# A change to a kernel

A Trainium2 kernel in raw Bass. Each change is traced through the code before it is run; then its result is given, and at the end why.

## The inputs

From the reference program:

~~~python
D_MODEL = 1024
BATCH = 1
SEQ = 256
DEPTH = 2
N_A_LAYERS = DEPTH // 2
N_B_LAYERS = DEPTH - N_A_LAYERS
QB = 128
DA_HEAD_DIM = 64
DA_HEADS = D_MODEL // (2 * DA_HEAD_DIM)
DA_QK = DA_HEADS * 2 * DA_HEAD_DIM
DA_V = DA_HEADS * 2 * DA_HEAD_DIM
DA_IN = 2 * DA_QK + DA_V + DA_V
LAMBDA_INIT = tuple(0.8 - 0.6 * math.exp(-0.3 * l) for l in range(N_A_LAYERS))
SB_HEAD_DIM = 64
SB_HEADS = D_MODEL // SB_HEAD_DIM
SB_W = SB_HEADS * SB_HEAD_DIM
SB_IN = SB_W + SB_W
ROPE_THETA = 500000.0
ROT_DIM = DA_HEAD_DIM // 4
RMS_EPS = 1e-6
N_AB_LAYERS = (DEPTH + 1) // 2
N_C_LAYERS = DEPTH // 2
M_HEADS = 4
M_QK_DIM = 64
M_V_DIM = 128
M_CHUNK = 64
GATE_SOFTCAP = 15.0
G_HEADS = 4
G_K_DIM = 128
G_V_DIM = 128
G_CHUNK = 64
SHORT_CONV = 4
C_HEADS = 8
C_K_DIM = D_MODEL // C_HEADS
C_V_DIM = D_MODEL // C_HEADS
C_CHUNK = 32
D_FF = 2816
FFN_CONV = 3
EPS = 1e-6
M_QK = M_HEADS * M_QK_DIM
M_V = M_HEADS * M_V_DIM
G_QK = G_HEADS * G_K_DIM
G_V = G_HEADS * G_V_DIM
def setup_inputs(seed=0):
    out = dict(first_inputs(seed))
    for name, value in second_inputs(seed + 1).items():
        if name != "x":
            out[name + "_2"] = value
    return out
def setup_inputs(seed=0):
    import zlib
    import numpy as np
    out = dict(_drawn_inputs(seed))
    spreads = {}
    factors = {'a_q_norm': 3.567,
     'a_k_norm': 3.083,
     'a_lk2': 8.0,
     'a_subln': 2.781,
     'kv_norm': 4.094,
     'b_norm': 3.904,
     'norm_gains_2': 3.275,
     'ab_m_norm_2': 8.0,
     'ab_g_a_log_2': 8.0,
     'ab_g_dt_bias_2': 3.098,
     'ab_g_norm_2': 8.0,
     'c_lb_logits_2': 8.0,
     'c_norm_2': 8.0,
     'ffn_conv_b_2': 8.0}
    for name, (base, spread) in spreads.items():
        noise = np.random.default_rng([zlib.crc32(name.encode()), seed]).standard_normal(out[name].shape)
        drawn = base * np.exp(spread * noise) if base else spread * noise
        out[name] = __import__('jax').numpy.asarray(drawn.astype(out[name].dtype))
    for name, factor in factors.items():
        out[name] = (out[name] * factor).astype(out[name].dtype)
    return out
~~~

## The kernel

This version passes the check below. Parts that the changes do not touch are left out, as marked.

~~~python
import itertools
import math
import numpy as np
import concourse.bass as bass
from concourse import mybir
F32 = mybir.dt.float32
F32R = mybir.dt.float32r
I32 = mybir.dt.int32
ALU = mybir.AluOpType
ACT = mybir.ActivationFunctionType
AX = mybir.AxisListType
P = 128
D = 1024
S = 256
ST = S // P
KT = D // P
NC = 512
EPS = 1e-6
DA_HEADS, DA_DIM = 8, 64
# ... lines 20 to 24 left out
ROPE_THETA, ROT = 500000.0, 16
# ... lines 26 to 29 left out
PK = 2
PIECE = PK * NC
RAW, SPLIT, AHEAD = 4, 4, 2
SCR = 13312
# ... lines 34 to 60 left out
def constant_table():
# ... lines 62 to 78 left out
    half = ROT // 2
# ... lines 80 to 136 left out
def weight_pieces(a):
    pieces = []
    def quarter(w, col, i):
        pieces.append(w[i * PK * P:(i + 1) * PK * P, col:col + NC].reshape(PK, P, NC).transpose(1, 0, 2))
    def chunks(w, first, n):
        for c in range(n):
            for i in range(4):
                quarter(w, first + c * NC, i)
    def out(w, order=A_OUT):
        for c, i in order:
            quarter(w, c * NC, i)
# ... lines 148 to 158 left out
    for c in (0, 2, 1, 3, 4, 5, 6, 7):
        chunks(wa, c * NC, 1)
# ... lines 161 to 166 left out
    for c in (1, 0, 2):
        chunks(wab, AB_GQKV + c * NC, 1)
# ... lines 169 to 180 left out
    slots, last = [], [-1] * (SPLIT + 2)
# ... lines 182 to 186 left out
        last[best] = i
# ... lines 188 to 193 left out
class Engine:
    def __init__(self, nc, queue, name):
        self.queue, self.done, self.value = queue, nc.alloc_semaphore(f"{name}_done"), {}
# ... lines 197 to 199 left out
    def mark(self, *step):
        self.count += 1
        if step:
            self.value[step] = self.count
        return 1
    def also(self, *step):
        self.value[step] = self.count
    def wait_ge(self, other, *step):
        value = other.value.get(step, 1)
        if self.met.get(other.done.name, 0) < value:
            self.met[other.done.name] = value
            self.q.wait_ge(other.done, value)
def build(nc, a, out):
# ... lines 213 to 217 left out
    def sb(name, *shape, dt=F32):
        return nc.alloc_sbuf_tensor(name, [P, *shape], dt)
    raw = [sb(f"raw{i}", PIECE) for i in range(RAW)]
    w_hi = [sb(f"w_hi{i}", PIECE, dt=F32R) for i in range(SPLIT)]
    w_lo = [sb(f"w_lo{i}", PIECE, dt=F32R) for i in range(SPLIT)]
    x_res = sb("x_res", ST, D)
    normed = sb("normed", ST, D)
    big_at = nc.sbuf_base
    big = sb("big", 4 * ST * D)
    feat_at = nc.sbuf_base
    feat = sb("feat", 16, S)
    for i in range(2):
        for at, split in ((0, w_hi), (1, w_lo)):
            split.append(nc.alloc_sbuf_tensor_at(f"w_early{at}{i}", [P, PIECE], F32R,
                                                 offset=feat_at + 4 * PIECE * (2 * i + at)))
    scr_at = nc.sbuf_base
    scr = sb("scr", SCR)
    def over_scr(name, at, *shape):
        return nc.alloc_sbuf_tensor_at(name, [P, *shape], F32R, offset=scr_at + 4 * at)
    def over_big(name, at, *shape):
# ... lines 238 to 243 stand in the diff
    const = sb("const", N_CONST)
    first = sb("first", N_FIRST)
    cols = sb("cols", 6 * P)
    post_gain = sb("post_gain", D)[:, :]
    par = sb("par", N_PAR)
    small = sb("small", 1024)
    gate_w = sb("gate_w", KT, 16)
    psum = nc.alloc_psum_tensor("psum", [P, 8, NC], F32)
    def c_(name, lo=0, hi=None):
        at, n = CONST[name]
        return const[:, at + lo:at + (n if hi is None else hi)]
# ... lines 255 to 257 left out
    def view(buf, at, *dims):
        n = 1
        for d in dims:
            n *= d
        v = buf[:, at:at + n]
        if len(dims) == 1:
            return v
        names = "abcd"[:len(dims)]
        return v.rearrange(f"p ({' '.join(names)}) -> p {' '.join(names)}",
                           **{m: d for m, d in zip(names[1:], dims[1:])})
# ... lines 268 to 278 left out
    def blk(j):
        return slice((j % 2) * P, (j % 2 + 1) * P)
# ... lines 281 to 292 left out
    def act_hi():
# ... lines 294 to 298 left out
        if held_before[i] is not None:
            act.wait_ge(pe, "used", held_before[i])
        if i in feat_free:
            act.wait_ge(pe, *feat_free[i])
        act.q.activation(w_hi[slot[i]][:, :], raw[i % RAW][:, :], ACT.Copy).then_inc(act.done, act.mark("hi", i))
# ... lines 304 to 306 left out
    def dve_lo():
# ... lines 308 to 311 left out
        dve.wait_ge(act, "hi", i)
        dve.q.tensor_tensor(w_lo[slot[i]][:, :], raw[i % RAW][:, :], w_hi[slot[i]][:, :].bitcast(F32),
# ... lines 314 to 317 left out
    def pe_take():
        i = pe.turn
        pe.turn += 1
        pe.wait_ge(act, "hi", i)
        return i, slot[i]
    def pe_lo(i):
        pe.wait_ge(dve, "lo", i)
    def mm(o, lhs, rhs, start=True, stop=True, loose=False):
        kw = {"skip_group_check": True} if loose else {}
        return pe.q.matmul(o, lhs, rhs, start=start, stop=stop, **kw)
# ... lines 328 to 334 left out
    EV = ("ev0", "ev")
    def by_bank(steps):
# ... lines 337 to 339 left out
        return [(e, "ev0", name, c)], [(e, "ev", name, c)]
    def pe_quarter(name, c, i, kind, src_t, u, pair, free=(), free1=(), first=False, between=None):
        banks = [2 * pair, 2 * pair + 1]
        n, s = pe_take()
        hi, lo = (view(w[s], 0, PK, NC) for w in (w_hi, w_lo))
        u_high, u_low = src_t
        if not first:
            pe.wait_ge(dve, u, "lo", i)
        if i == 0:
            for step in free:
                pe.wait_ge(*step)
        for b in range(2):
            if b == 1 and between:
                between()
            if i == 0 and b == 1:
                for step in free1:
                    pe.wait_ge(*step)
            ts, fs = slice(b * P, (b + 1) * P), [(f, slice(f * P, (f + 1) * P)) for f in (2 * b, 2 * b + 1)]
            for kk in range(PK):
                k = i * PK + kk
                if kind == "tokens":
                    mm(psum[:, banks[b], :], u_high[:, k, ts], hi[:, kk, :], k == 0, False, True)
                    mm(psum[:, banks[b], :], u_low[:, k, ts], hi[:, kk, :], False, False, True)
                else:
                    if first:
                        pe.wait_ge(dve, u, "lo", i, kk)
                    for f, cols_of in fs:
                        o = psum[:, banks[b], (f % 2) * S:(f % 2 + 1) * S]
                        mm(o, hi[:, kk, cols_of], u_high[:, k, :], k == 0 and f % 2 == 0, False, True)
                        mm(o, hi[:, kk, cols_of], u_low[:, k, :], False, False, True)
            if b == 0:
                pe_lo(n)
            for kk in range(PK):
                k = i * PK + kk
                if kind == "tokens":
                    last = mm(psum[:, banks[b], :], u_high[:, k, ts], lo[:, kk, :], False, k == KT - 1, True)
                else:
                    for f, cols_of in fs:
                        last = mm(psum[:, banks[b], (f % 2) * S:(f % 2 + 1) * S], lo[:, kk, cols_of], u_high[:, k, :], False,
                                  k == KT - 1, True)
            if b == 1:
                last.then_inc(pe.done, pe.mark("used", n))
            elif i == KT // PK - 1:
                last.then_inc(pe.done, pe.mark("half0", name, c))
        if i == KT // PK - 1:
            pe.also("half1", name, c)
    def pe_chunk(name, c, kind, src_t, u, pair, free=()):
        for i in range(4):
            pe_quarter(name, c, i, kind, src_t, u, pair, free)
    def token_products(n, i, t, src_t, bank):
        hi, lo = (view(w[slot[n]], 0, PK, NC) for w in (w_hi, w_lo))
        (u_high, u_low), ts = src_t, slice(t * P, (t + 1) * P)
        for kk in range(PK):
# ... lines 393 to 397 left out
        for kk in range(PK):
# ... lines 399 to 401 left out
    def act_token_half(name, c, dst, pair, norm=None):
        act.wait_ge(pe, "half0", name, c)
        scale = 1.0
# ... lines 405 to 407 left out
        act.q.activation(dst[:, 0], psum[:, 2 * pair, :], ACT.Copy, scale=scale).then_inc(
            act.done, act.mark("ev", name, c))
    def dve_token_half(name, c, dst, pair, norm=None):
        dve.wait_ge(pe, "half1", name, c)
# ... lines 412 to 415 left out
        else:
            dve.q.tensor_copy(dst[:, 1], psum[:, 2 * pair + 1, :]).then_inc(dve.done, dve.mark("ev", name, c))
    def act_feature_half(name, c, dst, pair, scale=1.0):
        act.wait_ge(pe, "half0", name, c)
        act.q.activation(dst[:, 0:2, :], psum[:, 2 * pair, :].rearrange("p (f t) -> p f t", f=2), ACT.Copy,
                         scale=scale).then_inc(act.done, act.mark("ev", name, c))
    def dve_feature_half(name, c, dst, pair, scale=1.0):
        dve.wait_ge(pe, "half1", name, c)
        dve.q.tensor_scalar(dst[:, 2:4, :], psum[:, 2 * pair + 1, :].rearrange("p (f t) -> p f t", f=2), scale, None,
                            ALU.mult).then_inc(dve.done, dve.mark("ev", name, c))
# ... lines 426 to 430 left out
        act.q.activation(dst, sums, ACT.Ln, scale=1.0 / n, bias=eps).then_inc(act.done, act.mark("ln", *step))
        act.wait_ge(act, "ln", *step)
        act.q.activation(dst, dst, ACT.Exp, scale=-0.5).then_inc(act.done, act.mark("rstd", *step))
# ... lines 434 to 448 left out
    rms_row = view(rms_buf, S, S)
    def pe_rms_row(name, bank, *free):
        for step in free:
# ... lines 452 to 455 left out
        last.then_inc(pe.done, pe.mark("rms_row", name))
    def dve_rms_row(name, bank):
        dve.wait_ge(pe, "rms_row", name)
        dve.q.tensor_copy(rms_row, psum[:, bank, 0:S]).then_inc(dve.done, dve.mark("rms_row", name))
    def dve_feature_rms(name, c, dst, pair, scale, norm, banks=range(2)):
        dve.wait_ge(dve, "rms_row", norm)
        for b in banks:
            dve.wait_ge(pe, f"half{b}", name, c)
            dve.q.scalar_tensor_tensor(dst[:, 2 * b:2 * b + 2, :],
                                       psum[:, 2 * pair + b, :].rearrange("p (f t) -> p f t", f=2), scale,
                                       rms_row.unsqueeze(1).broadcast_to([P, 2, S]), ALU.mult, ALU.mult).then_inc(
                dve.done, dve.mark(EV[b], name, c))
    def pe_feature(name, src, kk, ready, bank=None):
        b = 4 + kk if bank is None else bank
        for step in ready:
# ... lines 471 to 484 left out
    def act_first_features(name, dst, gain):
        act.wait_ge(pe, "turned", name, 0)
        for k in range(2):
            act.q.activation(dst[0][:, k, :], x_turned(k), ACT.Copy, scale=gain(k)).then_inc(
                act.done, act.mark("hi", name, 0, k))
    def dve_first_features(name, dst, gain):
        for k in range(2):
            dve.wait_ge(act, "hi", name, 0, k)
# ... lines 493 to 495 left out
    def act_feature(name, kk, dsts, turned=None, bank=None):
        b = 4 + kk if bank is None else bank
        act.wait_ge(pe, "turned", turned or name, kk)
        for (hi, lo), gain in dsts:
# ... lines 500 to 502 left out
        last.then_inc(act.done, act.mark("hi", name, kk))
    def dve_feature(name, kk, dsts, bank=None):
        b = 4 + kk if bank is None else bank
        dve.wait_ge(act, "hi", name, kk)
        for (hi, lo), gain in dsts:
# ... lines 508 to 516 left out
        for kk in range(KT // 2):
            pe_feature(name, src, kk, ready(kk) + free(kk))
    def act_features(name, dsts):
        for kk in range(KT // 2):
            act_feature(name, kk, dsts)
    def dve_features(name, dsts):
        for kk in range(KT // 2):
# ... lines 524 to 530 left out
        for step in ready:
# ... lines 532 to 536 left out
    def dve_head_norm(name, dst, o, gates, heads, sq, ready):
        sums, rstd = head_sums[name], head_rstd[name]
        for step in ready:
# ... lines 540 to 542 left out
        for t in range(ST):
            dve.wait_ge(act, "square", name, t)
            dve.q.tensor_reduce(sums[:, t, :], sq[:, t], AX.X, ALU.add).then_inc(dve.done, dve.mark("sums", name, t))
# ... lines 546 to 550 left out
    def dve_add(name, c):
        for t in range(ST):
            dst = x_res[:, t, c * NC:(c + 1) * NC]
            dve.wait_ge(pe, f"half{t}", name, c)
            dve.q.tensor_tensor(dst, psum[:, 2 * c + t, :], dst, ALU.add).then_inc(
# ... lines 556 to 559 left out
        for step in ready:
# ... lines 561 to 583 left out
    def pe_a_first():
        pe.turn += 1
        hi, lo = (view(w[0], 0, PK, NC) for w in (w_hi, w_lo))
        for b in range(2):
            ts = slice(b * P, (b + 1) * P)
            for k in range(PK):
                pe.wait_ge(act if k else dve, "first_hi", k)
                pe.wait_ge(act, "hi", "na", 0, k)
# ... lines 592 to 600 left out
        last.then_inc(pe.done, pe.mark("used", 0))
# ... lines 602 to 604 left out
    def act_first_hi():
        half = 1
        act.q.wait_ge(arrived[0], 16)
        cs = slice(NC, 2 * NC)
        act.q.activation(w_hi[0][:, cs], raw[0][:, cs], ACT.Copy).then_inc(act.done, act.mark("first_hi", half))
        act.also("hi", 0)
    def dve_first_hi():
        dve.q.wait_ge(in_half, 16)
        dve.q.tensor_copy(w_hi[0][:, 0:NC], raw[0][:, 0:NC]).then_inc(dve.done, dve.mark("first_hi", 0))
    def dve_first_lo(half):
        dve.wait_ge(act if half else dve, "first_hi", half)
        cs = slice(half * NC, (half + 1) * NC)
        dve.q.tensor_tensor(w_lo[0][:, cs], raw[0][:, cs], w_hi[0][:, cs].bitcast(F32), ALU.subtract).then_inc(
# ... lines 618 to 620 left out
    def act_start():
        act.q.dma_start(first[:, :], a["first"]).then_inc(in_first, 16)
        act.q.dma_start(raw[0][:, 0:NC], a["pieces"][0, :, 0:NC]).then_inc(in_half, 16)
# ... lines 624 to 628 left out
        for kk in range(1, 4):
            act_feature("na", kk, NA)
            act_hi()
        for kk in range(KT // 2):
# ... lines 633 to 643 left out
        for kk in range(1, 4):
# ... lines 645 to 653 left out
        for kk in range(KT // 2):
# ... lines 655 to 659 left out
    def sp_program():
        sp_x(0)
        for i in range(n_pieces):
            if i >= RAW:
                sp.wait_ge(act, "hi", i - RAW)
                sp.wait_ge(dve, "lo", i - RAW)
            if i == 0:
                sp.q.dma_start(raw[0][:, NC:], a["pieces"][0, :, NC:]).then_inc(arrived[0], 16)
# ... lines 668 to 685 left out
        sp.q.dma_start(out[0, P:2 * P, NC:D], x_res[:, 1, NC:D]).then_inc(out_written, 16)
# ... lines 687 to 725 left out
    def act_a_gates(c):
        for b in range(2):
            act.wait_ge(pe, f"half{b}", "A", c)
            act.q.activation(a_chunk(c)[:, b], psum[:, b, :], ACT.Silu, scale=norm_rstd["na"][b]).then_inc(
                act.done, act.mark(EV[b], "A", c))
    def act_a_gate_end():
        act.wait_ge(dve, "ev", "A", 7)
# ... lines 733 to 760 left out
        for step in evicted("A", c):
# ... lines 762 to 771 left out
    def act_a_turned(c):
        act.wait_ge(pe, "A.turned", c)
        act.q.activation(a_feat(c)[:, :, 0:P], b4(A_TURN_BANK[c]), ACT.Copy, scale=qk_col[:, c % 2:c % 2 + 1]).then_inc(
# ... lines 775 to 779 left out
    def dve_a_sum(c):
        dve.wait_ge(act, "A.qk_sq", c)
        dve.q.tensor_reduce(qk_sum[:, c], qk_sq[c % 2].rearrange("p t (g d) -> p t g d", d=DA_DIM), AX.X,
                            ALU.add).then_inc(dve.done, dve.mark("A.qk_sum", c))
    def dve_a_rope(c):
        x = a_groups(c)
        if c % 2:
            dve.wait_ge(act, "rstd", "A.qk", c)
            dve.q.tensor_tensor(x, x, qk_rstd[:, c].unsqueeze(3).broadcast_to([P, ST, 8, DA_DIM]), ALU.mult).then_inc(
# ... lines 789 to 792 left out
        for i, part in enumerate((t1, t2, t1, t2)):
# ... lines 794 to 798 left out
        dve.q.tensor_tensor(t2, parts[:, 2], parts[:, 3], ALU.add).then_inc(dve.done, dve.mark("A.rope", c))
# ... lines 800 to 835 left out
        for step in evicted("A", 4 + h // 4):
# ... lines 837 to 845 left out
    def act_a_mixed(h):
# ... lines 847 to 849 left out
        act.q.activation(mixed_t[h % 2], bt[:, 0:3 * P], ACT.Copy).then_inc(act.done, act.mark("A.mixT", h))
# ... lines 851 to 888 left out
    def dve_a_out(h):
        dve.wait_ge(pe, "A.value", h)
        dve.q.tensor_tensor(ao_tok[:, :, h * P:(h + 1) * P], bo[:, 0:S].rearrange("p (t n) -> p t n", t=ST),
                            inv[:, h, :, 0].unsqueeze(2).broadcast_to([P, ST, P]), ALU.mult).then_inc(
# ... lines 893 to 904 left out
    def dve_a_pair_sum(e):
        dve.wait_ge(act, "A.ao_sq", e)
        dve.q.tensor_reduce(ao_sum[:, e], head_sq[e % 2].rearrange("p t (h n) -> p t h n", n=P), AX.X,
                            ALU.add).then_inc(dve.done, dve.mark("A.ao_sum", e))
    def dve_a_pair_gate(e):
        dve.wait_ge(act, *(("A.gate", 1) if e >= 2 else ("ev", "A", 6)))
# ... lines 911 to 913 left out
    def dve_a_pair_norm(e):
# ... lines 915 to 917 left out
        dve.q.tensor_tensor(y, y, ao_rstd[:, e].unsqueeze(3).broadcast_to([P, ST, 2, P]), ALU.mult).then_inc(
# ... lines 919 to 922 left out
    def pe_a_out(n):
        c, i = A_FIRST[n]
        free = [[(act, "A.mixT", DA_HEADS - 1)], [(dve, "A.out", DA_HEADS - 1)]] if c else by_bank(a_evicted(7))
# ... lines 926 to 937 left out
        for step in range(DA_HEADS + 2):
# ... lines 939 to 964 left out
        for kk in range(2):
            pe_nb_feature(kk)
        pe_a_out(7)
    def act_a():
# ... lines 969 to 976 left out
        act.q.activation(causal_r[:, :], c_("causal_neg"), ACT.Copy).then_inc(act.done, act.mark("A.causal"))
# ... lines 978 to 994 left out
        for step in range(DA_HEADS + 2):
# ... lines 996 to 1043 left out
        for kk in range(2):
# ... lines 1045 to 1051 left out
    def dve_a_parameters():
# ... lines 1053 to 1056 left out
        for i, (name, half) in enumerate((("cos", 0), ("sin", 1), ("sin", 0), ("cos", 1))):
# ... lines 1058 to 1064 left out
        dve.q.tensor_reduce(lam_s, lam_p, AX.X, ALU.add).then_inc(dve.done, dve.mark("A.lam_s"))
# ... lines 1066 to 1091 left out
        for step in range(DA_HEADS + 2):
# ... lines 1093 to 1169 left out
    def b_features(c):
        return (kt if c < 2 else qt)[:, 4 * (c % 2):4 * (c % 2) + 4, :]
# ... lines 1172 to 1193 left out
    def b_evicted(c):
        return evicted("B", c) if c in (4, 5) else [(dve, "ev", "B", c)]
    def pe_b_scores(hp):
# ... lines 1197 to 1200 left out
        rows = [slice(64 * c, 64 * c + 64) for c in range(2)]
# ... lines 1202 to 1213 left out
        for part in (soft_hi[i], soft_lo[i]):
            for c in range(2):
                mm(zz[:, c, :], sb_neg_r[:, :], part[:, c, :], False, False, True)
        for part in (soft_hi[i], soft_lo[i]):
# ... lines 1218 to 1220 left out
    def pe_b_value(hp):
        i, bank = hp % 2, 2 + hp % 2
        pe.wait_ge(act, "B.stick", hp)
        for step in evicted("B", 4) + evicted("B", 5):
# ... lines 1225 to 1227 left out
        heads = [(c, slice(64 * c, 64 * c + 64), slice((2 * hp + c) * 64, (2 * hp + c) * 64 + 64)) for c in range(2)]
# ... lines 1229 to 1234 left out
    def yb_tiles(kk):
        return slice(2 * kk, 2 * kk + 2)
    def act_yb(kk):
        act.wait_ge(dve, "B.gated", YB_PART[kk])
        act.wait_ge(pe, "B.quarter", 12 + kk)
        act.q.activation(u2_t[0][:, yb_tiles(kk), :], by_t[:, yb_tiles(kk), :], ACT.Copy).then_inc(
            act.done, act.mark("hi", "yb", kk))
    def dve_yb(kk):
        dve.wait_ge(act, "hi", "yb", kk)
        dve.q.tensor_tensor(u2_t[1][:, yb_tiles(kk), :], by_t[:, yb_tiles(kk), :],
                            u2_t[0][:, yb_tiles(kk), :].bitcast(F32), ALU.subtract).then_inc(
# ... lines 1246 to 1256 left out
    def act_b_neg():
        act.q.wait_ge(in_const, 16)
        act.q.activation(sb_neg_r[:, :], c_("sb_neg"), ACT.Copy)
        act.q.activation(neg_ones_r[:, :], c_("neg_ones"), ACT.Copy)
        act.q.activation(sb_bias_r[:, :], c_("sb_bias"), ACT.Copy).then_inc(act.done, act.mark("B.neg"))
# ... lines 1262 to 1266 left out
    def act_b_gate():
        part = by_t[:, B_PARTS[0], :]
        act.wait_ge(dve, "ev", "B", 6)
        act.q.activation(part, b_gates(6), ACT.Exp, scale=-1.0).then_inc(act.done, act.mark("B.gate_exp"))
        act.wait_ge(act, "B.gate_exp")
        act.q.activation(part, part, ACT.Ln, bias=1.0).then_inc(act.done, act.mark("B.gate_ln"))
    def act_b_gate_part():
        part = by_t[:, B_PARTS[0], :]
        act.wait_ge(act, "B.gate_ln")
        act.q.activation(part, part, ACT.Exp, scale=-1.0).then_inc(act.done, act.mark("B.gate", 0))
    def act_b_gate_end():
        act.q.preload_act_table_set("silu_and_others")
        for b in range(2):
            act.wait_ge(dve, EV[b], "B", 7)
# ... lines 1281 to 1286 left out
    def dve_b_plus(hp):
        i = hp % 2
        dve.wait_ge(act, "B.ln", hp)
        dve.q.scalar_tensor_tensor(soft[i], sb_z[i], 0.0, work[i], ALU.max, ALU.add).then_inc(
# ... lines 1291 to 1299 left out
            dve.done, dve.mark("B.soft", hp))
    B_PARTS = (slice(0, 4), slice(4, 6), slice(6, 8))
    def dve_b_first_silu():
        dve.wait_ge(act, "B.gate", 0)
        dve.q.tensor_tensor(b_gates(6), b_gates(6), by_t[:, B_PARTS[0], :], ALU.mult).then_inc(
            dve.done, dve.mark("B.gate"))
    def dve_b_gated(part):
        tiles = B_PARTS[part]
        if part:
            dve.wait_ge(act, "B.gate", part)
        else:
            dve.wait_ge(dve, "B.gate")
# ... lines 1312 to 1317 stand in the diff
        return range(4 * step, 4 * step + 4) if step < 2 else range(6 + step, 7 + step)
    lbm, lbe, lbs, lb, q_scale = tiny(8), tiny(2, 8), tiny(8), tiny(8), tiny(8)
    lg = cols[:, ROW["lb"]:ROW["lb"] + 16].rearrange("p (l k) -> p l k", l=2)
    def act_lower_bounds():
        act.wait_ge(dve, "C.lb0")
        act.q.activation(lbe, lbe, ACT.Exp).then_inc(act.done, act.mark("C.lb"))
    def dve_lower_bounds():
        dve.q.wait_ge(in_rows, 16)
        dve.q.tensor_tensor(lbm, lg[:, 0, :], lg[:, 1, :], ALU.max).then_inc(dve.done, dve.mark("C.lbm"))
        dve.wait_ge(dve, "C.lbm")
        dve.q.tensor_tensor(lbe, lg, lbm.unsqueeze(1).broadcast_to([P, 2, 8]), ALU.subtract).then_inc(
            dve.done, dve.mark("C.lb0"))
        dve.wait_ge(act, "C.lb")
        dve.q.tensor_tensor(lbs, lbe[:, 0, :], lbe[:, 1, :], ALU.add).then_inc(dve.done, dve.mark("C.lb1"))
# ... lines 1332 to 1334 left out
        dve.q.tensor_tensor(lbe, lbe, lbs.unsqueeze(1).broadcast_to([P, 2, 8]), ALU.mult).then_inc(
            dve.done, dve.mark("C.lb3"))
        dve.wait_ge(dve, "C.lb3")
        dve.q.tensor_tensor(lb, lbe[:, 0, :], lbe[:, 1, :], ALU.add).then_inc(dve.done, dve.mark("C.lb4"))
        dve.wait_ge(dve, "C.lb4")
        dve.q.tensor_tensor(lb, lb, lbe[:, 0, :], ALU.subtract).then_inc(dve.done, dve.mark("C.lb5"))
        dve.wait_ge(dve, "C.lb5")
        dve.q.tensor_scalar(lb, lb, 0.0, None, ALU.max).then_inc(dve.done, dve.mark("C.lb6"))
        dve.wait_ge(dve, "C.lb6")
        dve.q.tensor_scalar(q_scale, lb, -1.0, 1.0, ALU.mult, ALU.add).then_inc(dve.done, dve.mark("C.lb7"))
        dve.wait_ge(dve, "C.lb7")
        dve.q.tensor_scalar(q_scale, q_scale, P ** -0.5, None, ALU.mult).then_inc(dve.done, dve.mark("C.lb"))
    def pe_b():
        pe.q.wait_ge(in_const, 16)
        for c in range(4):
# ... lines 1350 to 1357 stand in the diff
                elif (c, i) == (0, 2):
                    pe_rms_row("nb", 2, (dve, "Ao", "x", 0))
        pe.wait_ge(dve, "nb2", "lo", 3)
# ... lines 1361 to 1367 stand in the diff
        for step in range(2, HP + 1):
            if step >= 3:
                pe_b_value(step - 3)
            pe_b_sum(step - 2)
            pe_b_quarter(6 + step)
            if step < HP:
                pe_b_scores(step)
        pe_b_value(6)
        pe_b_sum(7)
        pe_b_quarter(15)
        pe_b_value(7)
        for n, (c, i) in enumerate(A_OUT):
            pe_quarter("Bo", c, i, "tokens", u2_t, "yb", c,
# ... lines 1381 to 1384 left out
    def act_b():
        for c in range(4):
            for i in range(4):
                act_hi()
                if (c, i) == (0, 0):
                    act_rms_tile("nb", "Ao", 0)
                    act_feature("nb", 2, NB)
                    act_feature("nb", 3, NB)
                elif c == 0 and i < 3:
                    if i == 1:
                        act_rms_tile("nb", "Ao", 1)
                    act.wait_ge(pe, "half1", "Ao", 1)
                    for kk in (2 * i - 2, 2 * i - 1):
                        act.wait_ge(dve, "nb", "lo", kk)
                        act_feature("nb2", kk, NB2, "nb")
# ... lines 1400 to 1405 stand in the diff
        for n in b_quarters(1):
            act_b_quarter(n)
        for step in range(2, HP + 1):
            act_b_soft(step - 1)
            act_b_quarter(6 + step)
            act_b_stick(step - 2)
            if step == 6:
                act_b_gate()
            elif step == 7:
                act_b_gate_part()
        act_b_quarter(15)
# ... lines 1417 to 1428 left out
        for kk in range(2):
            act_feature("n00", kk, N00)
    def dve_b():
        dve.q.wait_ge(in_const, 16)
        for c in range(4):
            for i in range(4):
                dve_lo()
                if (c, i) == (0, 0):
                    dve_feature("nb", 2, NB)
                    dve_feature("nb", 3, NB)
                elif (c, i) == (0, 1):
                    dve_feature("nb2", 0, NB2)
                    dve_feature("nb2", 1, NB2)
                elif (c, i) == (0, 2):
# ... lines 1443 to 1449 stand in the diff
            dve_b_quarter(n)
        dve_b_plus(0)
        dve_b_soft(0)
        for n in b_quarters(1):
            dve_b_quarter(n)
        for step in range(2, HP + 1):
            if step >= 3:
                dve_b_out(step - 3)
            dve_b_plus(step - 1)
            dve_b_soft(step - 1)
            dve_b_quarter(6 + step)
            if step == 7:
                dve_b_first_silu()
            elif step == 8:
# ... lines 1464 to 1468 left out
        dve_feature_rms("B", 7, b_gates(7), 0, 1.0, "nb")
# ... lines 1470 to 1488 left out
    o_gate = view(big, 1032, ST, NC)
    g_gate = view(big, 2056, ST, NC)
# ... lines 1491 to 1500 left out
    gu = over_scr("gu", 0, 2, 4, ST, P)
    after_r, unit_r, late_r = (over_scr(n, 3072 + i * P, P) for i, n in enumerate(("after_r", "unit_r", "late_r")))
# ... lines 1503 to 1523 left out
    id4 = ident.unsqueeze(1).broadcast_to([P, 4, P])
    LAST = len(LEVELS) - 1
    K_, Q_, V_, M_ = range(4)
# ... lines 1527 to 1533 left out
    def row_bcast(tokens, h, dst):
        for t in range(ST):
            last = tr(dst[:, t * P:(t + 1) * P], tokens[:, t, h:h + 1].broadcast_to([P, P]))
# ... lines 1537 to 1539 left out
    def over_heads(v):
        return v.unsqueeze(2).broadcast_to([P, 4, P])
    def ab_evicted(c):
        return [(dve, "ev", "AB", c)] if c < 4 else [(act, "ev", "AB", c)] if c > 4 else evicted("AB", c)
    AB_FREE = {0: [[(dve, "Bo", "x0", 0)], [(dve, "Bo", "x0", 1)]], 1: [[(dve, "Bo", "x", 0)], [(dve, "Bo", "x", 1)]]}
    def pe_ab_quarter(c, i, between=None):
        free = AB_FREE.get(c) or by_bank(ab_evicted(5 if c == 6 else c - 2))
        pe_quarter("AB", c, i, "features" if c < 4 else "tokens", u_t, "n00", AB_PAIR[c], *free,
                   between=between)
    def act_gate_w():
        act.q.wait_ge(in_gate_w, 16)
        act.wait_ge(dve, "B.gated", 2)
        act.q.activation(gate_both[:, :, 0, :], gate_w[:, :, :], ACT.Copy).then_inc(act.done, act.mark("AB.gate_w"))
# ... lines 1553 to 1556 left out
    def pe_gate_rows():
        pe.wait_ge(dve, "AB.gate_w")
        for k in range(KT):
# ... lines 1560 to 1562 left out
            mm(psum[0:32, 4, 0:S], both, u_t[0][:, k, :], k == 0, False, True)
            last = mm(psum[0:32, 4, 0:S], both, u_t[1][:, k, :], False, k == KT - 1, True)
# ... lines 1565 to 1591 left out
        act.q.activation(a_pos, a_pos, ACT.Exp, scale=-1.0).then_inc(act.done, act.mark("AB.a_exp"))
# ... lines 1593 to 1596 left out
    def dve_gates():
        dve.wait_ge(act, "AB.b_exp")
        dve.q.tensor_scalar(beta, beta, 1.0, None, ALU.add).then_inc(dve.done, dve.mark("AB.b_one"))
        dve.wait_ge(act, "AB.a_exp")
        dve.q.tensor_scalar(a_s, a_pos, 2.0, None, ALU.add).then_inc(dve.done, dve.mark("AB.a_two"))
# ... lines 1602 to 1611 left out
        for term in (15, 13, 11, 9, 7, 5, 3):
            dve.wait_ge(dve, "AB.series", term + 2)
            dve.q.scalar_tensor_tensor(a_log1, a_log1, 1.0 / term, a_s2, ALU.add, ALU.mult).then_inc(
                dve.done, dve.mark("AB.series", term))
        dve.wait_ge(dve, "AB.series", 3)
        dve.q.scalar_tensor_tensor(a_log1, a_log1, 1.0, a_s, ALU.add, ALU.mult).then_inc(
# ... lines 1618 to 1621 left out
        dve.q.scalar_tensor_tensor(a_log1, g_tok[:, :, 8:12], 0.0, a_log1, ALU.max, ALU.add).then_inc(
# ... lines 1623 to 1633 left out
    def dve_u():
# ... lines 1635 to 1638 left out
        dve.q.scalar_tensor_tensor(a_tok, th[:, :, 0:4], 15.0, u_tok, ALU.mult, ALU.add).then_inc(
# ... lines 1640 to 1661 left out
    CONV = {K_: (8, "conv_g", 12, 4), Q_: (4, "conv_g", 12, 0), V_: (12, "conv_g", 12, 8), M_: (0, "conv_m", 4, 0)}
# ... lines 1663 to 1667 left out
    def act_tap3(c):
        tiles, taps, stride, base = CONV[c]
        act.wait_ge(dve, "ev", "AB", c)
# ... lines 1671 to 1673 left out
    def dve_taps_of(c, fs):
        tiles, taps, stride, base = CONV[c]
        for tap in (2, 1, 0):
            back = 3 - tap
            for f in fs:
# ... lines 1679 to 1683 left out
                dve.q.scalar_tensor_tensor(dst[:, back:], raw_cv[c % 2][:, f, 0:S - back],
                                           col(taps, tap * stride + base + f), dst[:, back:], ALU.mult,
                                           ALU.add).then_inc(dve.done, dve.mark("tap", c, tap, f))
        dve.also("conv", c)
    def act_v_product(n):
        tiles, taps, stride, base = CONV[V_]
# ... lines 1690 to 1692 left out
        else:
            act.wait_ge(dve, "AB.add", 0)
# ... lines 1695 to 1698 left out
    def dve_v_add(n):
        dve.wait_ge(act, "AB.product", n)
        dve.wait_ge(act, "tap3", V_, 3)
        if n:
            dve.wait_ge(dve, "AB.add", n - 1)
        dst = gv[:, :, n + 1:]
        dve.q.tensor_tensor(dst, dst, taps_out[n % 2][:, :, 0:S - n - 1], ALU.add).then_inc(
# ... lines 1706 to 1708 left out
    def act_conv_silu(c):
        tiles = CONV[c][0]
        act.wait_ge(dve, "conv", c)
        act.q.activation(cv[:, tiles:tiles + 4, :], cv[:, tiles:tiles + 4, :], ACT.Silu).then_inc(
# ... lines 1713 to 1718 left out
    def pe_ss(c, bank, free):
        pe.wait_ge(act, "AB.sq", c)
        pe.wait_ge(*free)
# ... lines 1722 to 1731 left out
    def act_after():
        act.q.activation(unit_r[:, :], ident, ACT.Copy)
        act.q.activation(late_r[:, :], c_("after"), ACT.Copy, scale=NEG)
        act.q.activation(after_r[:, :], c_("after"), ACT.Copy).then_inc(act.done, act.mark("AB.after"))
    def dve_gate_parts():
        hi, lo = (gate_parts[:, i].bitcast(F32R) for i in range(2))
        dve.wait_ge(dve, "AB.gate")
        dve.q.tensor_copy(hi, gate).then_inc(dve.done, dve.mark("AB.gate_hi"))
# ... lines 1740 to 1746 left out
    def pe_gsum():
        pe.wait_ge(dve, "AB.gu", 1)
        pe.wait_ge(act, "AB.after")
        pe.wait_ge(dve, "rms_row", "n00")
# ... lines 1751 to 1766 left out
    def act_rk():
        act.wait_ge(pe, "AB.ss_tok", K_)
        act.q.activation(ln_rk, ss_tokens(5), ACT.Copy, scale=-0.5).then_inc(act.done, act.mark("AB.ln_rk"))
# ... lines 1770 to 1843 left out
    def act_eps_q_tokens():
        act.wait_ge(pe, "AB.ss_tok", Q_)
        act.q.activation(eps_q, ss_tokens(4), ACT.Copy).then_inc(act.done, act.mark("AB.eps_q"))
# ... lines 1847 to 1853 left out
    def h4(b, half=0):
# ... lines 1855 to 1893 left out
    def act_yy(i):
        g = slice(0, P) if i < LAST else halves[1]
        for q in range(2):
            act.wait_ge(pe, "AB.cx", i, q)
            act.q.activation(quad(yy, q)[g], h4(4 + q)[g], ACT.Copy).then_inc(act.done, act.mark("AB.yy", i, q))
# ... lines 1899 to 1942 left out
    def dve_cm(i):
# ... lines 1944 to 1951 left out
        dve.q.tensor_tensor(cm[i % 2], at_near, level_mask(i).unsqueeze(1).broadcast_to([P, 8, HB]), ALU.mult).then_inc(
            dve.done, dve.mark("AB.cm", i))
    def pe_cb():
        for step in ab_evicted(4):
# ... lines 1956 to 1960 left out
    def dve_dm():
        dve.wait_ge(pe, "AB.cb")
        for c in (2, 3):
            dve.wait_ge(dve, "ev", "AB", c)
# ... lines 1965 to 1974 left out
        act.q.activation(dm, dm, ACT.Exp, scale=-1.0).then_inc(act.done, act.mark("AB.dm"))
# ... lines 1976 to 2027 left out
    def dve_m_gated():
        dve.wait_ge(act, "ev", "AB", 5)
        dve.wait_ge(dve, "AB.hm", 1)
        dve.wait_ge(dve, "conv", V_)
        dve.q.scalar_tensor_tensor(by_head(ym[:, :, 0:NC]), by_head(o_gate), 1.0, hm, ALU.add, ALU.mult).then_inc(
            dve.done, dve.mark("gated", "M"))
    def dve_m_sums():
        dve.wait_ge(act, "square", "M")
        dve.q.tensor_reduce(head_sums["M"], m_sq, AX.X, ALU.add).then_inc(dve.done, dve.mark("sums", "M"))
# ... lines 2037 to 2039 left out
    def dve_m_heads():
# ... lines 2041 to 2043 left out
        dve.q.tensor_tensor(y, y, head_rstd["M"].unsqueeze(3).broadcast_to([P, ST, 4, P]), ALU.mult).then_inc(
# ... lines 2045 to 2048 left out
    def dve_g_gated(t):
        dve.wait_ge(act, "ev", "AB", 6)
        dve.wait_ge(*((dve, "AB.o", 1) if t else (act, "AB.o", 0)))
        dve.q.tensor_tensor(by_head(ym[:, :, NC:])[:, t], o_raw[:, t], by_head(g_gate)[:, t], ALU.mult).then_inc(
            dve.done, dve.mark("gated", "G", t))
    def dve_g_sums(t):
        sums = head_sums["G"][:, t, :]
        dve.wait_ge(act, "square", "G", t)
        dve.q.tensor_reduce(sums, g_sq[:, t], AX.X, ALU.add).then_inc(dve.done, dve.mark("sum", "G", t))
        dve.wait_ge(dve, "sum", "G", t)
        dve.wait_ge(act, "AB.eps_q")
        dve.q.scalar_tensor_tensor(sums, sums, 1.0 / P, eps_q[:, t, :], ALU.mult, ALU.add).then_inc(
# ... lines 2061 to 2066 left out
        act.q.activation(rstd, rstd, ACT.Exp, scale=-0.5).then_inc(act.done, act.mark("rstd", "G", t))
# ... lines 2068 to 2107 left out
    def act_n(t):
        act.wait_ge(pe, "AB.n", t)
        act.wait_ge(pe, "AB.cx", LAST, 1)
        act.q.activation(v_new[:, t], b4(6), ACT.Copy).then_inc(act.done, act.mark("AB.n", t))
# ... lines 2112 to 2120 left out
    def act_state():
        act.wait_ge(pe, "AB.state")
        act.q.activation(state, b4(7), ACT.Copy).then_inc(act.done, act.mark("AB.state"))
    def act_o0():
        act.wait_ge(pe, "AB.o", 0)
        act.q.activation(o_raw[:, 0], b4(4), ACT.Copy).then_inc(act.done, act.mark("AB.o", 0))
# ... lines 2127 to 2157 left out
    def dve_o1():
        dve.wait_ge(pe, "AB.o", 1)
        dve.wait_ge(dve, "AB.qs")
        dve.q.tensor_tensor(o_raw[:, 1], o_raw[:, 1], b4(4), ALU.add).then_inc(dve.done, dve.mark("AB.o", 1))
    def pe_mix0(n):
        c, i = A_OUT[n]
        free = by_bank(ab_evicted(6)) if c else [[(dve, "yab", "lo", 0)], [(dve, "yab", "lo", 1)]]
# ... lines 2165 to 2172 left out
        for kk in range(2, 4):
# ... lines 2174 to 2246 left out
    def act_ab():
# ... lines 2248 to 2304 left out
        act.wait_ge(pe, "half0", "AB", 4)
        act.wait_ge(pool, "AB.v1")
        act.q.activation(v1[:, 0, :, 0:P], b4(0), ACT.Copy, scale=norm_rstd["n00"][0]).then_inc(
# ... lines 2308 to 2322 left out
        for b in range(2):
            act.wait_ge(pe, f"half{b}", "AB", 5)
# ... lines 2325 to 2340 left out
        for b in range(2):
            act.wait_ge(pe, f"half{b}", "AB", 6)
# ... lines 2343 to 2355 left out
    def dve_ab():
# ... lines 2357 to 2415 left out
        dve.wait_ge(pe, "half1", "AB", 4)
# ... lines 2417 to 2471 left out
        kk = k // 2
# ... lines 2473 to 2477 left out
    def act_out_square(stage, t, c):
        act.wait_ge(pe, f"half{t}", stage, c)
# ... lines 2480 to 2492 left out
        act.q.activation(rstd, rstd, ACT.Exp, scale=-0.5).then_inc(act.done, act.mark("rstd", stage, t))
# ... lines 2494 to 2498 left out
    def dve_out_add(stage, t):
        dve.wait_ge(act, "rstd", stage, t)
        for c in range(2):
            cs = slice(c * NC, (c + 1) * NC)
            dve.wait_ge(dve, "gain", stage, t, c)
            dve.q.scalar_tensor_tensor(x_res[:, t, cs], gained[stage[:-1]][:, t, cs], post_rstd[stage][:, t:t + 1],
                                       x_res[:, t, cs], ALU.mult, ALU.add).then_inc(
# ... lines 2506 to 2515 left out
    def act_tile_feature(norm, t, kk, dst):
# ... lines 2517 to 2520 left out
        last.then_inc(act.done, act.mark("hi", norm, t, kk))
    def dve_tile_feature(norm, t, kk, dst):
        ts, gain = slice(t * P, (t + 1) * P), gain_of(norm)
        dve.wait_ge(act, "hi", norm, t, kk)
# ... lines 2525 to 2532 left out
    def pe_mix_end(l, src_t, u):
        stage, norm, taken = f"mix{l}", f"n{l}2", []
        for c, i in A_OUT[4:]:
# ... lines 2536 to 2539 left out
            if i == 3:
                last.then_inc(pe.done, pe.mark("half0", stage, c))
        for n, (c, i) in zip(taken, A_OUT[4:]):
# ... lines 2543 to 2545 left out
            token_products(n, i, 1, src_t, 2 * c + 1).then_inc(pe.done, pe.mark("used", n))
# ... lines 2547 to 2559 left out
        for kk in range(4):
# ... lines 2561 to 2564 left out
        for kk in range(4):
# ... lines 2566 to 2578 left out
        for kk in range(4):
# ... lines 2580 to 2582 left out
        for kk in range(4):
# ... lines 2584 to 2602 left out
    def pe_up(l, j):
# ... lines 2604 to 2609 left out
        for part, n in enumerate(pieces):
            pe_lo(n)
            up_low(j, part, view(w_lo[slot[n]], 0, 2, KT // 2, P)).then_inc(pe.done, pe.mark("used", n))
        pe.also("up", l, j)
    def pe_ups_first(l):
        stage, norm, taken = f"mix{l}", f"n{l}2", []
        def tile_high(j, part, t, kks=range(KT // 2)):
            hi, ts = view(w_hi[slot[taken[2 * j + part]]], 0, 2, KT // 2, P), slice(t * P, (t + 1) * P)
# ... lines 2618 to 2624 left out
        def lows(j):
            for part in range(2):
                n = taken[2 * j + part]
                pe_lo(n)
                up_low(j, part, view(w_lo[slot[n]], 0, 2, KT // 2, P)).then_inc(pe.done, pe.mark("used", n))
# ... lines 2630 to 2646 left out
        for part in range(2):
            tile_high(0, part, 1)
        lows(0)
        for part in range(2):
# ... lines 2651 to 2653 left out
    def act_up(l, j):
# ... lines 2655 to 2658 left out
        act.q.activation(up_sum[j % 2], psum[:, bank:bank + 2, 0:S], ACT.Copy).then_inc(act.done, act.mark("up", l, j))
    def dve_up_sum(l, j):
        bank = 2 * (j % 2)
        dve.wait_ge(act, "up", l, j)
        dve.q.tensor_tensor(up_sum[j % 2], psum[:, bank:bank + 2, S:2 * S], up_sum[j % 2], ALU.add).then_inc(
# ... lines 2664 to 2666 left out
        dve.wait_ge(dve, "rms_row", f"n{l}2")
# ... lines 2668 to 2678 left out
    def dve_taps(l, j):
        dve.wait_ge(act, "tap2", l, j)
        for i, tap in ((0, 1), (1, 1), (0, 0), (1, 0)) if j < FT - 1 else ((0, 1), (0, 0), (1, 1), (1, 0)):
# ... lines 2682 to 2684 left out
            dve.q.scalar_tensor_tensor(conv[j % 2][:, i, back:], up_sum[j % 2][:, i, 0:S - back],
                                       col(f"tap{tap}_{l}", j + i * FT), conv[j % 2][:, i, back:], ALU.mult,
                                       ALU.add).then_inc(dve.done, dve.mark(f"tap{tap}", l, j, i))
# ... lines 2688 to 2700 left out
    def act_hid(l, j):
# ... lines 2702 to 2704 left out
        act.q.activation(hid[j % HIDDEN][0][:, :], prod[j % 2], ACT.Copy).then_inc(act.done, act.mark("hid", l, j))
# ... lines 2706 to 2711 left out
        for part in range(2):
# ... lines 2713 to 2716 left out
    def pe_down(l, j):
# ... lines 2718 to 2726 left out
        last.then_inc(pe.done, pe.mark("used", n))
        pe.also("down", l, j)
    def pe_down_ends(l):
        stage, ends, taken = f"f{l}", range(FT - LAST_DOWN, FT), {}
        for j in ends:
# ... lines 2732 to 2734 left out
            for c in range(2):
# ... lines 2736 to 2739 left out
                if j == FT - 1:
                    last.then_inc(pe.done, pe.mark("half0", stage, c))
        for j in ends[:-2]:
# ... lines 2743 to 2745 left out
            last.then_inc(pe.done, pe.mark("used", taken[j]))
            pe.also("down", l, j)
        for c in range(2):
# ... lines 2749 to 2751 left out
            for j in ends[-2:]:
                down_hi(taken[j], j, 1, c)
                last = down_lo(taken[j], j, 1, c)
                if c:
                    last.then_inc(pe.done, pe.mark("used", taken[j]))
                    pe.also("down", l, j)
                elif j == FT - 1:
                    last.then_inc(pe.done, pe.mark("half1", stage, 0))
# ... lines 2760 to 2867 left out
    def pe_c_first():
        norm, taken = "n10", []
        def tile_high(i, t):
            hi, ts = view(w_hi[slot[taken[i]]], 0, PK, NC), slice(t * P, (t + 1) * P)
# ... lines 2872 to 2898 left out
    def pe_c_quarter(n):
        c = n // 4
        free = ([], [], [(dve, "ev", "C", 0)], [(dve, "ev", "C", 0)])[c] if c < 4 else c_evicted(c - 2)
# ... lines 2902 to 3042 left out
        dst = c_pair(qd, n, g, 1)
# ... lines 3044 to 3048 left out
        dst = c_pair(kd_f, n, g, 0)
# ... lines 3050 to 3057 left out
        dst = group_near(g).rearrange("p j (b two n) -> p j b two n", two=2, n=n)[:, :, :, 1, :]
# ... lines 3059 to 3065 left out
        for lo in range(0, P, NEAR):
# ... lines 3067 to 3086 left out
        for step in c_evicted(4 + g):
# ... lines 3088 to 3158 left out
        for kk in range(4):
# ... lines 3160 to 3213 left out
        for kk in range(4):
# ... lines 3215 to 3333 left out
~~~

## The check

Each version is built for the chip and then run in the instruction-level simulator with its race detector on. The run must end, and the outputs must be finite and agree with the reference within bounds. A version can fail by a data race, a semaphore race, a deadlock, NaN or inf, wrong values, a read of memory that it has not written, or a refusal by the build. The simulator fills memory that was never written with NaN and refuses most reads of bytes that still belong to an earlier tile.

## Change 1, to the kernel above

~~~diff
--- before.py
+++ after.py
@@ -238,6 +238,7 @@
         return nc.alloc_sbuf_tensor_at(name, [P, *shape], F32R, offset=big_at + 4 * at)
     u_t = (sb("u_hi", KT, S, dt=F32R), over_scr("u_lo", SCR - 2048, KT, S))
     u2_t = (sb("u2_hi", KT, S, dt=F32R), over_scr("u2_lo", SCR - 4096, KT, S))
+    u2_pair = over_scr("u2_pair", SCR - 4096, 4, KT, S)[:, 0:4:3]
     y_t = (u2_t[0], u_t[1])
     hid = [(over_scr(f"hid_hi{i}", 2048 + i * 2 * S, S), over_scr(f"hid_lo{i}", 2048 + (2 * i + 1) * S, S))
            for i in range(HIDDEN)]
@@ -1312,6 +1313,51 @@
         dve.wait_ge(dve, "B.out", tiles.stop - 1)
         dve.q.tensor_tensor(by_t[:, tiles, :], bo_t[:, tiles, :], b_gate[:, tiles, :], ALU.mult).then_inc(
             dve.done, dve.mark("B.gated", part))
+    B_WIDE = {2: 0, 3: 4}
+    def pe_b_wide_quarter(c, i, free, free1):
+        n, s = pe_take()
+        hi, lo = (view(w[s], 0, PK, NC) for w in (w_hi, w_lo))
+        pe.wait_ge(dve, "nb2", "lo", i)
+        for b in range(2):
+            if i == 0:
+                for step in (free, free1)[b]:
+                    pe.wait_ge(*step)
+            tiles = [(psum[:, B_WIDE[c] + f, :], slice(f * P, (f + 1) * P)) for f in (2 * b, 2 * b + 1)]
+            for kk in range(PK):
+                k = i * PK + kk
+                for o, cols_of in tiles:
+                    mm(o.rearrange("p (a s) -> p a s", a=2), hi[:, kk, cols_of], u2_pair[:, :, k, :], k == 0, False, True)
+            if b == 0:
+                pe_lo(n)
+            for kk in range(PK):
+                k = i * PK + kk
+                for o, cols_of in tiles:
+                    last = mm(o[:, S:2 * S], lo[:, kk, cols_of], u2_t[0][:, k, :], False, k == KT - 1, True)
+            if b == 1:
+                last.then_inc(pe.done, pe.mark("used", n))
+            elif i == KT // PK - 1:
+                last.then_inc(pe.done, pe.mark("half0", "B", c))
+        if i == KT // PK - 1:
+            pe.also("half1", "B", c)
+    def b_wide(c, b, part):
+        return psum[:, B_WIDE[c] + 2 * b:B_WIDE[c] + 2 * b + 2, part * S:(part + 1) * S]
+    def act_b_wide(c):
+        for b in range(2):
+            act.wait_ge(pe, f"half{b}", "B", c)
+            act.q.activation(b_features(c)[:, 2 * b:2 * b + 2, :], b_wide(c, b, 0), ACT.Copy, scale=b_scale(c)).then_inc(
+                act.done, act.mark("B.wide", c, b))
+    def dve_b_wide(c):
+        for b in range(2):
+            dst = b_features(c)[:, 2 * b:2 * b + 2, :]
+            dve.wait_ge(act, "B.wide", c, b)
+            dve.q.scalar_tensor_tensor(dst, b_wide(c, b, 1), b_scale(c), dst, ALU.mult, ALU.add).then_inc(
+                dve.done, dve.mark("B.wide", c, b))
+        dve.wait_ge(dve, "rms_row", "nb")
+        for b in range(2):
+            dst = b_features(c)[:, 2 * b:2 * b + 2, :]
+            dve.wait_ge(dve, "B.wide", c, b)
+            dve.q.tensor_tensor(dst, dst, rms_row.unsqueeze(1).broadcast_to([P, 2, S]), ALU.mult).then_inc(
+                dve.done, dve.mark(EV[b], "B", c))
     def b_scale(c):
         return 1.0 if c < 2 else SB_DIM ** -0.5
     def b_quarters(step):
@@ -1350,8 +1396,15 @@
             before = {0: [[(dve, "Ao", "x0", 0)], [(dve, "Ao", "x0", 1)]],
                       1: [[(dve, "Ao", "x", 0), (dve, "rms_row", "nb")], [(dve, "Ao", "x", 1)]]
                       }.get(c) or by_bank(b_evicted(c - 2))
+            if c == 2:
+                before = [[(dve, "ev", "B", 0)], [(dve, "ev", "B", 1)]]
+            elif c == 3:
+                before = [[(dve, "nb2", "lo", 3)], []]
             for i in range(4):
-                pe_quarter("B", c, i, "features", u_t if c < 2 else u2_t, "nb" if c < 2 else "nb2", c % 2, *before)
+                if c in B_WIDE:
+                    pe_b_wide_quarter(c, i, *before)
+                    continue
+                pe_quarter("B", c, i, "features", u_t, "nb", c % 2, *before)
                 if (c, i) == (0, 0):
                     for kk in range(2, 4):
                         pe_nb_feature(kk)
@@ -1361,7 +1414,7 @@
         for step in range(2):
             for n in b_quarters(step):
                 pe_b_quarter(n)
-                if n == 4 * step:
+                if n == (1, 4)[step]:
                     for ready in b_evicted(1) + b_evicted(3):
                         pe.wait_ge(*ready)
                     pe_b_scores(step)
@@ -1400,6 +1453,8 @@
             if c == 0:
                 act_lower_bounds()
                 act_b_neg()
+            elif c in B_WIDE:
+                act_b_wide(c)
         for n in b_quarters(0):
             act_b_quarter(n)
         act_b_soft(0)
@@ -1443,7 +1498,10 @@
                     dve_rms_row("nb", 2)
                     dve_feature("nb2", 2, NB2)
                     dve_feature("nb2", 3, NB2)
-            dve_feature_rms("B", c, b_features(c), c % 2, b_scale(c), "nb")
+            if c in B_WIDE:
+                dve_b_wide(c)
+            else:
+                dve_feature_rms("B", c, b_features(c), c % 2, b_scale(c), "nb")
             if c == 0:
                 dve_lower_bounds()
         for n in b_quarters(0):
~~~

### Trace

1. The hunks, in order.
 - Hunk 1 adds `u2_pair`, an F32R view at word SCR-4096 of `scr`, shape [4, KT, S], sliced `0:4:3`.
 - Hunk 2 adds `B_WIDE` (chunk 2 on banks 0-3, chunk 3 on banks 4-7), `pe_b_wide_quarter`, `b_wide`, `act_b_wide` and `dve_b_wide`. New steps are ("B.wide", c, b) on act and dve. The steps half0, half1, used, ev0 and ev keep their names.
 - Hunk 3 changes `before` for c = 2 and 3 and sends those chunks to the wide routine.
 - Hunk 4 moves `pe_b_scores(0)` from after quarter 0 to after quarter 1.
 - Hunk 5 adds `act_b_wide(c)` after the four `act_hi` of chunks 2 and 3.
 - Hunk 6 replaces `dve_feature_rms` by `dve_b_wide` for those chunks.

2. Does `u2_pair` stay on owned bytes? It starts at word 13312-4096 = 9216 and covers 4·8·256 = 8192 words, to 17408, which is 4096 past the end of `scr`. The allocations after `scr` are `u_hi` (2048 words) and `u2_hi` (2048 words), with only definitions and overlays between. Index 0 is words 9216-11264, which is `u2_lo`. Index 1 is `u_lo` and index 2 is `u_hi`, at 13312-15360. Index 3 is 15360-17408, which is `u2_hi`. The sizes are large multiples of 32 bytes, so padding should not shift them. The slice `0:4:3` takes 0 and 3: the low part, then the high part. It rests on sequential placement, which `scr_at = nc.sbuf_base` just before `sb("scr", SCR)` also uses.

3. Nothing writes under the name `u2_pair`. Its bytes are written as F32R through `u2_t` by `act_feature("nb2", ...)` and `dve_feature("nb2", ...)`. The wait `pe.wait_ge(dve, "nb2", "lo", i)` covers tiles 2i and 2i+1, and the DVE side itself begins with `dve.wait_ge(act, "hi", name, kk)`. At i = 0, k is 0 and 1; at i = 3, k is 6 and 7. The bytes are there. A builder check that tracked F32R producers by tensor name instead of by address would be a remaining risk; no printed line shows one.

4. Is the matmul shaped legally? The moving operand `u2_pair[:, :, k, :]` is [P, 2, 256], 512 columns with an outer step of 3·2048 = 6144 elements. The partition dimension is the first. The output is one whole bank viewed as [P, 2, 256]. The Trainium skill's PSUM page limits one output to one bank of 512 fp32, and this meets it exactly. The stationary slice is 128 columns.

5. Are the sums right? For tile f, `hi[:, kk, cols_of]` multiplies u_low into columns 0-255 and u_high into 256-511. The later `lo` product with `u2_t[0]` adds to columns 256-511. The three terms of the old `pe_quarter` are all present. Start is true only at k = 0, once per bank, and sets all 512 columns. With k = 1 and onward it is false. Because each f has its own bank, no first_mm clears another tile's bits, unlike the old form where two tiles shared a bank and needed `f % 2 == 0`.

6. Are banks 0-3 free for chunk 2? Chunks 0 and 1 used pairs 0 and 1. For b = 0, banks 0 and 1 wait on (dve, "ev", "B", 0), the second eviction, which follows ev0 on the same strict FIFO. For b = 1, banks 2 and 3 wait on (dve, "ev", "B", 1). The rms row in bank 2 was copied earlier on DVE, before chunk 1's eviction. Closed.

7. Are banks 4-7 free for chunk 3? `pe_feature` uses b = 4 + kk, so the turned nb tiles sit there. Both the nb and nb2 reads take them; the last is nb2 lo 3 on DVE at (0, 2), after all nb reads. Each DVE read follows the ACT read it waits for. The wait (dve, "nb2", "lo", 3) at b = 0 precedes b = 1 on PE, so the empty `free1` is enough.

8. Who reads while PE writes? At i = 3, b = 0, the last matmul into banks 0 and 1 marks half0; PE goes on in banks 2 and 3. ACT reads columns 0-255 of banks 0 and 1 after half0. DVE reads columns 256-511 only after `dve.wait_ge(act, "B.wide", c, b)`. Meanwhile ACT may read banks 2 and 3 and PE may write 4 and 5. No bank × quadrant has two engines at once, as the PSUM page requires.

9. What of chunk 4 on banks reused from chunk 2? The body of `pe_b_quarter` is left out, so its exact wait is not visible. If it waits on ev0 and ev of B 2, these marks now come after both "B.wide" reads of chunk 2 on DVE, so even ev0 implies that banks 0-3 are drained. Chunk 5 starts at n = 4, after `b_evicted(1) + b_evicted(3)` at n == 1, so everything of chunks 2 and 3 is drained.

10. Scores: they move later, from n = 0 to n = 1, still behind the ev B 3 wait. Banks 4-7 of chunk 3 are therefore read out before any score could land there. ACT runs quarters 0-3 before `act_b_soft(0)`, so no engine waits for the score before quarter 1.

11. Is the eviction legal and ordered? `b_wide(c, b, 0)` is psum[:, 2 banks, 256], matching dst [P, 2, S]. The `scalar_tensor_tensor` has one PSUM input and one SBUF input, which suits the one-PSUM rule. ACT writes dst, DVE reads it after the wait and rewrites it; the multiply by `rms_row` waits on (dve, "B.wide", c, b), so the same-engine read-after-write is guarded. The scale 1/8 applies to both parts: s·a + s·b, then times the row. Values agree with the old ones.

12. ACT is a new writer of chunks 2 and 3 in qt. Could it overwrite an early weight slot or an old reader's bytes? The definition of qt is left out. The old DVE write was gated by half0 and half1 of the same chunk, and `act_b_wide` waits on the same PE steps. PE has by then waited on the DVE lows it consumed, so those DVE writes are ordered before ACT too. If qt were F32R, the intermediate would be rounded; `feat` is plain F32 and no printed line says otherwise.

13. Deadlock? For chunk 2, PE needs ACT hi and DVE lo, both issued before either evictor's half waits. Next `act_b_wide(2)` waits for half1 B 2, and PE reaches that without chunk 3 pieces. DVE then waits on ACT, never the reverse. Chunk 3 repeats this. PE's chunk 2 wait for ev B 1 depends on half1 B 1, already issued. No cycle.

14. Weighing: the riskiest new access is the read through `u2_pair`, past the end of `scr` and under a name with no writer. The allocation order in step 2 and `pe.wait_ge(dve, "nb2", "lo", i)` close it. The remaining doubt is in left-out bodies (`pe_b_quarter`, qt's type). The forecast is that the version passes.

Verdict before the run: it passes the check (chance of passing: 83 in 100).

### Result

The version read memory that it had not written, or went out of bounds.

~~~text
RuntimeError: Attempt to read data for sbuf tensor u2_pair_55 (id: 31) accessed memory that's potentially conflicting with
  - u2_hi (line 219, 
~~~

## Trying a fix

The message, cut after "line 219,", says that a read through `u2_pair` touched bytes that belong to `u2_hi`. In `pe_b_wide_quarter` the moving operand `u2_pair[:, :, k, :]` takes block 0, words 9216 to 11264 from the start of `scr`, and block 3, words 15360 to 17408. The `nb2` features were written there through `u2_t`, under the names `u2_lo` and `u2_hi`. The address and the waits hold, but no instruction writes under `u2_pair`, so its bytes never become its own. The new `u2_pair` line set this off. A repair must write and read both blocks as one tensor. Changing `u2_t` at its definition serves every writer and reader, block 0 included, and `y_t` follows; mending single reads would leave the pair without a writer.

~~~diff
--- before.py
+++ after.py
@@ -238,6 +238,8 @@
         return nc.alloc_sbuf_tensor_at(name, [P, *shape], F32R, offset=big_at + 4 * at)
     u_t = (sb("u_hi", KT, S, dt=F32R), over_scr("u_lo", SCR - 2048, KT, S))
-    u2_t = (sb("u2_hi", KT, S, dt=F32R), over_scr("u2_lo", SCR - 4096, KT, S))
-    u2_pair = over_scr("u2_pair", SCR - 4096, 4, KT, S)[:, 0:4:3]
+    u2_room = sb("u2_hi", KT, S, dt=F32R)
+    u2_blocks = over_scr("u2_pair", SCR - 4096, 4, KT, S)
+    u2_t = (u2_blocks[:, 3, :, :], u2_blocks[:, 0, :, :])
+    u2_pair = u2_blocks[:, 0:4:3]
     y_t = (u2_t[0], u_t[1])
     hid = [(over_scr(f"hid_hi{i}", 2048 + i * 2 * S, S), over_scr(f"hid_lo{i}", 2048 + (2 * i + 1) * S, S))
~~~

The writers of `nb2` now write blocks 3 and 0 of the tensor that the wide matmul reads, so both blocks belong to it. The `u2_hi` allocation stays, so every address and the space total are unchanged. The risks are a left-out line that needs `u2_t[0]` as a tensor instead of a view, and a check that takes the operand's whole span, which encloses `u_lo` and `u_hi`. Left-out bodies could also hide a second fault. A pass is likelier than not. Chance of passing: 73 in 100.

The patched version passed the check.

The run confirms that the ownership refusal is gone once the `nb2` features are written and read as one tensor, and neither feared risk appeared; the patched version was not run on a chip. Addresses, instructions and waits are those of the failing version, so the patch quiets the check while the program does the same as before. It gives up no overlap and no part of the change. The try says that a repair must write and read both blocks as one tensor; that holds only if the single wide matmul is kept, since two matmuls that read `u2_t[1]` and `u2_t[0]` under their own names, as `pe_quarter` did, would also respect ownership. The definition of `NB2` is left out: that the `nb2` writers go through `u2_t` is inferred from the old reads, and the message and the passing run agree with it.

## Why change 1 failed

The check's own text gives the rule: the simulator "refuses most reads of bytes that still belong to an earlier tile". Bytes belong to the tensor they were written through, and a wait orders the data without changing the owner. Before the change, `pe_quarter` read `u_high` and `u_low` out of `u2_t`, the same tensors that the features were written through.

By the code's arithmetic the failing version addresses the intended, already written bytes, so only the checker objects to this read; neither version's chip behaviour was run.

The trace in hindsight. Step 3 went wrong. It set down the decisive fact, "Nothing writes under the name `u2_pair`", then let "The bytes are there", which holds by address, settle the read, and treated tracking by name only as a possible builder check on F32R producers ("no printed line shows one"), not as the simulator's ownership check. The check's text, together with the definitions of `u2_t` and `u2_pair`, showed before the run that both halves would be written under two names and read under a third.

Step 14 repeated the error: it ranked this read as the riskiest and closed it with address order and a wait, neither of which bears on ownership. Step 2's arithmetic recounts correctly. The legality and ordering steps 4 to 8 are not contradicted by the patched version, which keeps that code and passes.

To carry over. When a change adds an overlay tensor as a second view of live data, check that the bytes it reads were last written through that same tensor; correct addresses and a wait do not satisfy this simulator.
